# A change to a kernel

A Trainium2 kernel in raw Bass. Each change is traced through the code before it is run; then its result is given, and at the end why.

## The inputs

From the reference program:

~~~python
D_MODEL = 1024
BATCH = 1
SEQ = 256
DEPTH = 1
HEAD_DIM = 64
Q_BLOCK = 128
RMS_EPS = 1e-6
NEG_INF = -1e30
FORCE_SCORE = 1e9
N_BUCKETS = 32
BUCKET_EXACT = 16
BUCKET_MAX_DIST = 2048
A_HEADS = 4
A_CMP_LEN = 32
A_CMP_STRIDE = 16
A_PHI_HIDDEN = 128
A_SEL_BLOCK = 64
A_SEL_TOPK = 16
A_WINDOW = 512
B_GROUPS = ((128, 1), (512, 4), (2048, 16))
B_HEADS_PER_GROUP = 2
B_HEADS = B_HEADS_PER_GROUP * len(B_GROUPS)
C_HEADS = 4
D_HEADS = 4
D_Q_LORA = 256
D_KV_LORA = 128
D_NOPE = 64
D_ROPE = 32
D_VDIM = 64
ROPE_THETA = 10000.0
D_FF = 2816
FFN_CONV_WIDTH = 3
N_BRANCHES = 4
IN_SPLITS = (
    A_HEADS * HEAD_DIM,
    6 * HEAD_DIM,
    3 * A_HEADS,
    3 * B_HEADS * HEAD_DIM,
    3 * C_HEADS * HEAD_DIM,
    C_HEADS,
    D_Q_LORA,
    D_KV_LORA,
    D_ROPE,
)
D_IN = sum(IN_SPLITS)
A_OUT = A_HEADS * HEAD_DIM
B_OUT = B_HEADS_PER_GROUP * HEAD_DIM
C_OUT = C_HEADS * HEAD_DIM
D_OUT = D_HEADS * D_VDIM
DEPTH_2 = 2
CHUNK = 64
N_MEM = 256
EPS = 1e-6
IDX_HEADS = 8
def setup_inputs(seed=0):
    out = dict(first_inputs(seed))
    for name, value in second_inputs(seed + 1).items():
        if name != "x":
            out[name + "_2"] = value
    return out
def setup_inputs(seed=0):
    import zlib
    import numpy as np
    out = dict(_drawn_inputs(seed))
    spreads = {}
    factors = {'mla_q_norm': 3.219,
     'l0_ffn1_norm_2': 7.658,
     'l0_mix_norm_2': 3.895,
     'l0_a_q_norm_2': 8.0,
     'l0_a_k_norm_2': 8.0,
     'l0_idx_k_norm_2': 6.261,
     'l0_b_q_norm_2': 8.0,
     'l0_b_k_norm_2': 8.0,
     'l0_b_lq1_2': 8.0,
     'l0_b_lk1_2': 8.0,
     'l0_b_lq2_2': 21.416,
     'l0_b_subln_2': 8.0,
     'l0_mem_norm_2': 8.0,
     'l0_mem_src_norm_2': 8.0,
     'l0_mem_q_norm_2': 8.0,
     'l0_mem_k_norm_2': 8.0,
     'l0_ffn2_norm_2': 8.0,
     'l1_ffn1_norm_2': 8.0,
     'l1_mix_norm_2': 8.0,
     'l1_c_q_norm_2': 8.0,
     'l1_c_k_norm_2': 8.0,
     'l1_c_rel_bias_2': 4.272,
     'l1_mem_norm_2': 8.0,
     'l1_mem_src_norm_2': 8.0,
     'l1_mem_q_norm_2': 8.0,
     'l1_mem_k_norm_2': 8.0,
     'l1_ffn2_norm_2': 32.293,
     'l0_b_lk2_2': 8.0}
    for name, (base, spread) in spreads.items():
        noise = np.random.default_rng([zlib.crc32(name.encode()), seed]).standard_normal(out[name].shape)
        drawn = base * np.exp(spread * noise) if base else spread * noise
        out[name] = jnp.asarray(drawn.astype(out[name].dtype))
    for name, factor in factors.items():
        out[name] = (out[name] * factor).astype(out[name].dtype)
    return out
~~~

## The kernel

This version passes the check below. Parts that the changes do not touch are left out, as marked.

~~~python
import math
import numpy as np
import concourse.bass as bass
from concourse import mybir
F32 = mybir.dt.float32
F32R = mybir.dt.float32r
ACT = mybir.ActivationFunctionType
ALU = mybir.AluOpType
AX = mybir.AxisListType
P = 128
S = 256
NB = S // P
D = 1024
KT = D // P
# ... lines 15 to 23 left out
LEAD = 2
# ... lines 25 to 39 left out
        self.at, self.n = {}, 0
# ... lines 41 to 46 left out
CONST = Columns(ident=P, upto=P, ones=P, causal=S, cmp_mask=30, cmp_valid=2, cos=2 * 16, sin=2 * 16)
# ... lines 48 to 53 left out
def constants():
    c = np.zeros((P, CONST.n), np.float32)
    p = np.arange(P)
    CONST(c, "ident")[:] = np.eye(P)
# ... lines 58 to 61 left out
    end = np.arange(15) * 16 + 31
    for b in range(NB):
        t = b * P + p
        CONST(c, "cmp_mask")[:, 15 * b:15 * b + 15] = np.where(end[None, :] <= t[:, None], 0, NEG)
        CONST(c, "cmp_valid")[:, b] = t >= end[0]
# ... lines 67 to 84 left out
class Matrix:
    def __init__(self, first, count, width):
        self.first, self.count, self.width = first, count, width
        self.per = SLOT // width
        self.slots = -(-count // self.per)
    def slot(self, i):
        return self.first + i // self.per
    def offset(self, i):
        return i % self.per * self.width
    def ends_slot(self, i):
        return i == self.count - 1 or i % self.per == self.per - 1
# ... lines 96 to 102 left out
def first_in_columns():
    h64 = lambda base, i: list(range(base + 64 * i, base + 64 * i + 64))
    a_q, kv, b, c = 0, 256, 652, 1804
    tiles = []
    for t in range(2):
        tiles += h64(a_q, 2 * t) + h64(a_q, 2 * t + 1)
    tiles += h64(kv, 2) * 2 + h64(kv, 4) * 2 + h64(kv, 0) + h64(kv, 1)
    for base in (b, b + 384):
        for t in range(3):
            tiles += h64(base, 2 * t) + h64(base, 2 * t + 1)
    for base in (c, c + 256):
        for t in range(2):
            tiles += h64(base, 2 * t) + h64(base, 2 * t + 1)
    rows = (h64(kv, 3) + h64(kv, 5) + list(range(640, 652)) + list(range(b + 768, b + 1152))
            + list(range(c + 512, c + 768)) + list(range(2572, 2576)) + list(range(2576, 2992)))
    return tiles, rows
# ... lines 119 to 122 left out
def stream_plan():
# ... lines 124 to 137 left out
    out, first = {}, 0
    for name, count, width in plan:
        out[name] = Matrix(first, count, width)
        first += out[name].slots
    return out, first
def pack_stream(x):
# ... lines 144 to 149 left out
    tiles, rows = first_in_columns()
    pieces = {"in_t": by_chunk(w_in[:, tiles], P), "in_n": by_chunk(w_in[:, rows], HALF)}
# ... lines 152 to 179 left out
    for name, m in plan.items():
        assert len(pieces[name]) == m.count, name
        for i, piece in enumerate(pieces[name]):
            at = m.offset(i)
            out[m.slot(i), :, at:at + piece.shape[1]] = piece
# ... lines 185 to 211 left out
    first = [x[n][0] for n in ("norm_attn_pre", "norm_ffn_pre", "norm_attn_post", "norm_ffn_post")]
# ... lines 213 to 218 left out
NAMES = ["squares_ready", "sums_ready", "means_ready", "roots_ready", "rows_scaled", "tiles_turned",
# ... lines 220 to 222 left out
         "act_step", "dve_step", "sum_step", "rows_turned", "high_turned", "low_turned", "norm_squares",
# ... lines 224 to 228 left out
        self.engine, self.sem, self.n = engine, sem, 0
# ... lines 230 to 233 left out
class Core:
    def __init__(self, nc, stream):
# ... lines 236 to 245 left out
        self.low = self.over("low", [P, RING, SLOT], F32R, raw_at)
        self.high = t("high", [P, RING, SLOT], F32R)
        self.h = t("h", [P, NB, D])
        self.xh = t("xh", [P, KT, S], F32R)
# ... lines 250 to 275 left out
        self.gain = t("gain", [P, 2, D])
# ... lines 277 to 286 left out
        self.ident = CONST(self.const, "ident")
        self.products = self.spare[:, 0:768].rearrange("p (b g h d) -> p b g h d", b=NB, g=3, h=2)
        self.bank = [nc.alloc_psum_tensor(f"bank{i}", [P, HALF], F32) for i in range(8)]
# ... lines 290 to 306 left out
    def split_high(self, act, last):
        for n in range(self.act_next, min(last + LEAD, self.slots - 1) + 1):
            act.wait_ge(self.slot_loaded[n % RING], 16 * (n // RING + 1))
            act.activation(self.high[:, n % RING, :], self.raw[:, n % RING, :], ACT.Copy).then_inc(self.high_split, 1)
            self.act_next = n + 1
    def split_low(self, dve, last):
        for n in range(self.dve_next, min(last + LEAD, self.slots - 1) + 1):
# ... lines 314 to 318 left out
            dve.tensor_tensor(self.low[:, n % RING, :], self.raw[:, n % RING, :],
                              self.high[:, n % RING, :].bitcast(F32), ALU.subtract).then_inc(self.low_split, 1)
            self.dve_next = n + 1
    def piece(self, pe, m, i, width=None):
        if i % m.per == 0:
            pe.wait_ge(self.low_split, m.slot(i) + 1)
        at, r = m.offset(i), m.slot(i) % RING
        cut = slice(at, at + (width or m.width))
        return self.high[:, r, cut], self.low[:, r, cut]
# ... lines 328 to 332 left out
    def wait_output(self, engine, m, i, s, others):
        if m.ends_slot(i):
            engine.wait_ge(self.slot_used, m.slot(i) + 1)
        else:
            engine.wait_ge(s["banks_filled"], others)
def mm3(pe, out, left, right, start, stop):
    (lh, ll), (rh, rl) = left, right
    pe.matmul(out, lh, rh, start=start, stop=False)
    pe.matmul(out, lh, rl, start=False, stop=False)
# ... lines 342 to 350 stand in the diff
    def tensor(self, pe, s):
        pass
    def scalar(self, act, s):
        pass
    def vector(self, dve, s):
# ... lines 356 to 358 left out
class FirstLoads:
    def __init__(self, core, dram):
        self.core, self.dram = core, dram
# ... lines 362 to 364 left out
        rows = self.dram["x"].rearrange("(b p) d -> p b d", p=P)
        sp.dma_start(c.h[:, :, cut], rows[:, :, cut]).then_inc(c.x_loaded[half], 16)
    def left(self, sp):
        c, dram = self.core, self.dram
        n, gains = CONST.at["ident"][1], PARAM.at["gains"][1]
# ... lines 370 to 372 left out
    def tables(self, sp):
        c, dram = self.core, self.dram
        n, gains = CONST.at["ident"][1], PARAM.at["gains"][1]
# ... lines 376 to 380 left out
    def tensor(self, pe, s):
        c = self.core
        pe.wait_ge(c.table_loaded, 48)
        mm(pe, c.bank[4][0:10, 0:TOE], PARAM(c.param, "rel")[0:32], TABLE(self.table, "hot_rel")[0:32],
           True, True).then_inc(s["out_ready"], 1)
        mm(pe, c.bank[5][0:12, 0:TOE], PARAM(c.param, "t5")[0:32], TABLE(self.table, "hot_t5")[0:32],
           True, True).then_inc(s["out_ready"], 1)
# ... lines 388 to 397 left out
        for dst, src in self.pairs:
# ... lines 399 to 407 left out
class Turn(Stage):
    def __init__(self, core, batches, base=0):
        super().__init__(core)
        self.base, self.batches = base, []
# ... lines 412 to 429 left out
        return sum(engine in b for b in self.by[:g + 1])
    def bank(self, g):
        return self.core.bank[self.base + g % 4]
    def turn_rows(self, pe, s, n):
        for g, need, sources, width, kind, dst, gain in self.batches[n][1]:
# ... lines 435 to 441 left out
            for j, src in enumerate(sources):
                last = pe.transpose(self.bank(g)[0:width, j * P:(j + 1) * P], src, self.core.ident)
# ... lines 444 to 447 left out
        for i, src, factor, at in segments:
# ... lines 449 to 456 left out
    def copy_high(self, act, s, n):
        for g, need, sources, width, kind, dst, gain in self.batches[n][1]:
# ... lines 459 to 463 left out
            if gain is None:
                i = act.activation(out, ps, ACT.Copy)
            else:
                i = act.activation(out, ps, ACT.Copy, scale=gain)
# ... lines 468 to 471 left out
        for i, src, factor, at in segments:
# ... lines 473 to 478 left out
        for i, src, factor, at in segments:
# ... lines 480 to 486 left out
        for i, src, factor, at in segments:
# ... lines 488 to 493 left out
    def copy_low(self, dve, s, n):
        for g, need, sources, width, kind, dst, gain in self.batches[n][1]:
# ... lines 496 to 499 left out
            if kind == "pair":
                dve.wait_ge(s["turned_by_act"], self.drained("act", g))
                hi = dst[0].bitcast(F32)
                if gain is None:
# ... lines 504 to 506 left out
            elif gain is None:
# ... lines 508 to 511 left out
    def tensor(self, pe, s):
        for n in range(len(self.batches)):
            self.turn_rows(pe, s, n)
# ... lines 515 to 519 left out
        step = Steps(dve, s["dve_step"])
        for n in range(len(self.batches)):
            self.scale_rows(dve, s, n, step)
            self.copy_low(dve, s, n)
class Source:
# ... lines 525 to 536 stand in the diff
            last = pe.transpose(self.bank(k)[:, b * P:(b + 1) * P], self.rows[:, b, k * P:(k + 1) * P],
                                self.core.ident)
        return last
    def high(self, act, k):
        scale = 1.0 if self.gain is None else self.gain[:, k:k + 1]
        return act.activation(self.dst[0][:, k, :], self.bank(k), ACT.Copy, scale=scale)
    def low(self, dve, k):
        high, low = self.dst[0][:, k, :].bitcast(F32), self.dst[1][:, k, :]
        if self.gain is None:
            return dve.tensor_tensor(low, self.bank(k), high, ALU.subtract)
        return dve.scalar_tensor_tensor(low, self.bank(k), self.gain[:, k:k + 1], high, ALU.mult, ALU.subtract)
    def early_tensor(self, pe, s):
        for k in range(self.early):
            self.turn(pe, k).then_inc(s["next_turned"], 1)
    def early_highs(self, act, s):
        for k in range(self.early):
            act.wait_ge(s["next_turned"], k + 1)
            self.high(act, k).then_inc(s["next_high"], 1)
    def early_lows(self, dve, s):
        for k in range(self.early):
            dve.wait_ge(s["next_high"], k + 1)
# ... lines 558 to 566 stand in the diff
    def row(self, pe, s):
        if not self.norm:
            return
        c = self.core
        pe.wait_ge(s["low_turned"], self.tiles - self.early)
        pe.wait_ge(s["wide_ready"], 1)
        for b in range(NB):
            last = pe.transpose(c.bank[7][:, b * P:(b + 1) * P], c.inv_wide[:, b, :], c.ident)
        last.then_inc(s["wide_turned"], 1)
    def scalar(self, act, s, first=0, end=KT):
        self.highs(act, s, first, end)
        if self.norm:
# ... lines 579 to 585 stand in the diff
        for b in range(NB):
            act.activation(c.xn[:, b, :], self.rows[:, b, :], ACT.Square, accum_out=c.inv[:, b:b + 1])\
               .then_inc(s["norm_squares"], 1)
        act.wait_ge(s["norm_means"], 1)
        act.activation(c.inv[:, 0:2], c.inv[:, 0:2], ACT.Sqrt).then_inc(s["norm_roots"], 1)
    def vector(self, dve, s, factor=1.0, row=False, first=0, end=KT):
        self.lows(dve, s, first, end)
        if self.norm:
            self.vector_norms(dve, s, factor, row)
    def lows(self, dve, s, first=0, end=KT):
        for k in range(max(first, self.early), min(end, self.tiles)):
            dve.wait_ge(s["high_turned"], k - self.early + 1)
            self.low(dve, k).then_inc(s["low_turned"], 1)
    def vector_norms(self, dve, s, factor=1.0, row=False):
        c = self.core
        dve.wait_ge(s["norm_squares"], NB)
        dve.tensor_scalar(c.inv[:, 0:2], c.inv[:, 0:2], 1.0 / D, EPS, ALU.mult, ALU.add).then_inc(s["norm_means"], 1)
        dve.wait_ge(s["norm_roots"], 1)
        dve.reciprocal(c.inv[:, 2:4], c.inv[:, 0:2]).then_inc(s["inverse_ready"], 1)
# ... lines 605 to 614 left out
class ProjectTurned(Stage):
    def __init__(self, core, name, tiles, source, dram, loads, first):
        super().__init__(core)
        self.dram, self.first = dram, first
        self.m, self.tiles, self.source, self.loads = core.plan[name], tiles, source, loads
        self.last = [(t + 1) * KT - 1 for t in range(tiles)]
        self.others = [sum(not self.m.ends_slot(i) for i in self.last[:t + 1]) for t in range(tiles)]
# ... lines 622 to 624 left out
        for rows, n, heads in (("rel_rows", 0, 10), ("t5_rows", 1, 12)):
# ... lines 626 to 629 left out
    def tensor(self, pe, s):
        c = self.core
        for half in range(2):
            self.first.wait_rows(pe, half)
            self.source.tensor(pe, s, half * KT // 2, (half + 1) * KT // 2)
        for t in range(self.tiles):
            if t == 2:
                self.source.row(pe, s)
                self.first.tensor(pe, s)
            if t >= 4:
                pe.wait_ge(s["drained_by_dve"], t - 3)
            for k in range(KT):
                if t == 0:
                    self.source.arrive(pe, s, k)
                i = t * KT + k
                last = mm3(pe, c.bank[t % 4][:, 0:S], c.piece(pe, self.m, i), (c.xh[:, k, :], c.xl[:, k, :]),
                           k == 0, k == KT - 1)
            c.finish_output(last, self.m, i, s)
    def scalar(self, act, s):
        self.source.highs(act, s, 0, KT // 2)
        self.core.split_high(act, -LEAD)
        self.source.highs(act, s, KT // 2)
        self.core.split_high(act, 1 - LEAD)
        self.source.scalar_norms(act, s)
        self.core.split_high(act, self.m.slot(self.last[-1]))
    def vector(self, dve, s):
        c = self.core
        self.source.lows(dve, s, 0, KT // 2)
        c.split_low(dve, -LEAD)
        self.source.lows(dve, s, KT // 2)
        c.split_low(dve, 1 - LEAD)
        self.source.vector_norms(dve, s, row=True)
        for t in range(self.tiles):
            c.split_low(dve, self.m.slot(self.last[t]))
# ... lines 664 to 669 left out
class Project(Stage):
    def __init__(self, core, x, jobs, loads=None, source=None, scale=False, batches=None,
# ... lines 672 to 674 left out
        self.source, self.scale = source, scale
        self.x, self.jobs, self.loads = x, jobs, loads
        self.turn = Turn(core, batches or [None] * len(jobs), base=4)
# ... lines 678 to 688 left out
    def tensor(self, pe, s):
        c = self.core
        xh, xl = self.x
        if self.source:
            self.source.tensor(pe, s)
        for n, (m, i0, kts, width, dst) in enumerate(self.jobs):
            if n >= 2:
                self.rows_there(pe, s, n - 2)
            for j, k in enumerate(kts):
                if self.source and n == 0:
                    self.source.arrive(pe, s, k)
                w = c.piece(pe, m, i0 + j, width)
                for b in range(NB):
                    cut = slice(b * P, (b + 1) * P)
                    last = mm3(pe, c.bank[2 * (n % 2) + b][:, 0:width], (xh[:, k, cut], xl[:, k, cut]), w,
                               j == 0, j == len(kts) - 1)
                if j == len(kts) - 1:
                    c.finish_output(last, m, i0 + j, s)
                else:
                    c.release(last, m, i0 + j)
            if n and self.turn.batches[n - 1][1]:
                self.rows_there(pe, s, n - 1)
                self.turn.turn_rows(pe, s, n - 1)
        if self.turn.batches[-1][1]:
            self.rows_there(pe, s, len(self.jobs) - 1)
            self.turn.turn_rows(pe, s, len(self.jobs) - 1)
    def scalar(self, act, s):
# ... lines 716 to 719 left out
        for n, (m, i0, kts, width, dst) in enumerate(self.jobs):
            c.split_high(act, m.slot(i0 + len(kts) - 1))
            c.wait_output(act, m, i0 + len(kts) - 1, s, self.others[n])
            act.activation(dst[0], c.bank[2 * (n % 2)][:, 0:width], ACT.Copy,
                           scale=c.inv[:, 2:3] if self.scale else 1.0).then_inc(s["drained_by_act"], 1)
            if self.turn.batches[n][0]:
                self.rows_there(act, s, n)
                self.turn.square_rows(act, s, n)
            if n:
                self.turn.copy_high(act, s, n - 1)
        self.turn.copy_high(act, s, len(self.jobs) - 1)
    def vector(self, dve, s):
        c = self.core
        step = Steps(dve, s["dve_step"])
        if self.source:
            self.source.lows(dve, s)
            c.split_low(dve, self.jobs[0][0].slot(self.jobs[0][1]) + 1 - LEAD)
            self.source.vector_norms(dve, s)
        for n, (m, i0, kts, width, dst) in enumerate(self.jobs):
            c.split_low(dve, m.slot(i0 + len(kts) - 1))
            c.wait_output(dve, m, i0 + len(kts) - 1, s, self.others[n])
            ps = c.bank[2 * (n % 2) + 1][:, 0:width]
            if self.scale:
# ... lines 743 to 746 left out
            if self.turn.batches[n][0]:
                self.rows_there(dve, s, n)
                self.turn.scale_rows(dve, s, n, step)
            if n:
                self.turn.copy_low(dve, s, n - 1)
        self.turn.copy_low(dve, s, len(self.jobs) - 1)
class Residual(Stage):
    TAIL = 4
    def __init__(self, core, name, x, kts, factor=1.0, gain=None, loads=None, source=None, store=None):
        super().__init__(core)
        self.source, self.store, self.following = source, store, None
        self.m, self.x, self.kts, self.factor, self.gain, self.loads = core.plan[name], x, kts, factor, gain, loads
        if gain is None:
# ... lines 760 to 764 left out
    def wait_quarter(self, engine, s, n):
        if n < 3:
            engine.wait_ge(s["quarter_done"], n + 1)
        else:
            engine.wait_ge(self.core.slot_used, self.m.slot(self.m.count - 1) + 1)
    def gpsimd(self, pool, s):
# ... lines 771 to 774 left out
        if self.store is not None:
# ... lines 776 to 780 left out
    def tensor(self, pe, s):
        c, m = self.core, self.m
        xh, xl = self.x
        if self.source:
            self.source.tensor(pe, s)
        begin = self.kts - self.TAIL
        for k in range(begin):
            self.input_wait(pe, s, k)
            for half in range(2):
                i = 2 * k + half
                w = c.piece(pe, m, i)
                for b in range(NB):
                    last = mm3(pe, self.quarter(b, half)[1], (xh[:, k, block_cut(b)], xl[:, k, block_cut(b)]), w,
                               k == 0, False)
                c.release(last, m, i)
        for n, (b, half) in enumerate(self.order):
            for k in range(begin, self.kts):
                if n == 0:
                    self.input_wait(pe, s, k)
                i = 2 * k + half
                last = mm3(pe, self.quarter(b, half)[1], (xh[:, k, block_cut(b)], xl[:, k, block_cut(b)]),
                           c.piece(pe, m, i), k == 0, k == self.kts - 1)
                if n == 3:
                    c.release(last, m, i)
            if n < 3:
                last.then_inc(s["quarter_done"], 1)
# ... lines 807 to 812 stand in the diff
        if self.source:
            self.source.arrive(pe, s, k)
    def scalar(self, act, s):
# ... lines 816 to 828 stand in the diff
               .then_inc(s["squares_ready"], 1)
            if half:
                act.wait_ge(s["means_ready"], b + 1)
                act.activation(c.stat[:, 4 + b:5 + b], c.stat[:, 4 + b:5 + b], ACT.Sqrt).then_inc(s["roots_ready"], 1)
    def vector(self, dve, s):
        c = self.core
        last = self.m.slot(self.m.count - 1)
        if self.source:
            self.source.vector(dve, s)
        c.split_low(dve, last + 1 - LEAD)
        if self.gain is not None:
# ... lines 840 to 850 left out
        step = Steps(dve, s["sum_step"])
# ... lines 852 to 868 left out
class Ffn(Residual):
    def __init__(self, core, up, down, source, factor=1.0, gain=None, conv=False, loads=None, store=None):
        super().__init__(core, down, (core.hh, core.hl), FT, factor, gain, loads, store=store)
        self.up, self.conv, self.rows = core.plan[up], conv, source
# ... lines 873 to 875 left out
        self.silu = part(2 * S, 3, S)
        self.mixed = part(2 * S, 3, HALF)
        self.scaled_in = part(2 * S + 3 * HALF, 2, HALF)
    def row_factor(self, b):
# ... lines 880 to 886 stand in the diff
            if f >= 4:
                pe.wait_ge(s["partial_ready" if self.conv else "gates_ready"], f - 3)
            for part in range(2):
# ... lines 890 to 895 stand in the diff
                    c.release(last, self.up, i)
        super().tensor(pe, s)
    def input_wait(self, pe, s, k):
        pe.wait_ge(s["hidden_ready"], k + 1)
    def scalar(self, act, s):
# ... lines 901 to 905 left out
        c.split_high(act, self.up.first)
        for step in range(FT + 1 + late):
            if step < FT:
                c.split_high(act, self.up.first + step + 1)
            if step < FT and self.conv:
# ... lines 911 to 914 left out
                for part, col in ((0, f), (1, FT + f)):
                    last = act.activation(self.mixed[:, f % 3, part * S:(part + 1) * S],
                                          self.scaled_in[:, f % 2, part * S:(part + 1) * S], ACT.Identity,
                                          bias=bias[:, col:col + 1], scale=w[:, 2, col:col + 1])
# ... lines 919 to 924 left out
            if 0 <= step - late - 1 < FT:
                f = step - late - 1
                act.wait_ge(s["gates_ready"], f + 1)
                act.activation(c.hh[:, f, :], self.product[:, f % 2, :], ACT.Copy).then_inc(s["highs_ready"], 1)
        Residual.scalar(self, act, s)
    def vector(self, dve, s):
        c = self.core
        self.rows.lows(dve, s)
        c.split_low(dve, self.up.first + 1 - LEAD)
        self.rows.vector_norms(dve, s, self.factor, row=True)
# ... lines 935 to 938 left out
        for step in range(FT + 2 + late):
# ... lines 940 to 1006 left out
class Merge(Stage):
    TILES = ((0, 1), (2,), (3, 4), (5, 6))
    BANKS = ((4, 5, 6, 7), (2, 3, 0, 1), (4, 5, 6, 7), (2, 3, 0, 1))
    def __init__(self, core, dilated):
        super().__init__(core)
        self.dilated = dilated
        self.source = Source(core, core.o, (core.oh, core.ol), 7, base=2)
# ... lines 1014 to 1020 left out
    def gate(self, pe, first, end):
        c, m = self.core, self.last_gate
        for k in range(first, end):
            w = c.piece(pe, m, k)
            for b in range(NB):
                last = mm3(pe, c.bank[b][:, :], (c.xh[:, k, block_cut(b)], c.xl[:, k, block_cut(b)]), w,
                           k == 0, k == KT - 1)
            c.release(last, m, k)
    def branch(self, pe, s, n):
        c, m, kts = self.core, self.branches[n], self.TILES[n]
        for q in range(4):
# ... lines 1032 to 1038 left out
            else:
                c.release(last, m, m.count - 1)
    def tensor(self, pe, s):
        self.gate(pe, 0, KT // 2)
        pe.wait_ge(s["heads_joined"], 1)
        self.source.tensor(pe, s, 0, 6)
        self.gate(pe, KT // 2, KT - 1)
        self.source.tensor(pe, s, 6)
        self.gate(pe, KT - 1, KT)
        pe.wait_ge(s["low_turned"], self.source.tiles)
        self.branch(pe, s, 0)
        pe.wait_ge(s["gates_ready"], 16)
        self.branch(pe, s, 1)
        pe.wait_ge(s["products_ready"], 4)
        self.branch(pe, s, 2)
        pe.wait_ge(s["products_ready"], 8)
        self.branch(pe, s, 3)
# ... lines 1056 to 1058 left out
    def scalar(self, act, s):
        c = self.core
        m = self.last_gate
        def sigmoid(n, half):
            for b in range(NB):
                if (n, half) == (3, 1):
                    act.activation(gate_value(c, n, half, b), c.bank[b][:, :], ACT.Sigmoid, scale=c.inv[:, 2 + b:3 + b])\
# ... lines 1066 to 1070 left out
        c.split_high(act, m.first)
# ... lines 1072 to 1075 left out
        c.split_high(act, m.first + 1)
        self.source.scalar(act, s, 6)
        sigmoid(0, 1)
        c.split_high(act, self.branches[0].first)
# ... lines 1080 to 1082 left out
        act.wait_ge(c.slot_used, m.slot(KT - 1) + 1)
        sigmoid(3, 1)
        c.split_high(act, self.branches[3].first)
    def vector(self, dve, s):
        c = self.core
        def product(n, q):
# ... lines 1089 to 1092 left out
            else:
                dve.wait_ge(c.slot_used, m.slot(m.count - 1) + 1)
# ... lines 1095 to 1098 left out
        self.source.vector(dve, s, first=0, end=6)
        c.split_low(dve, self.last_gate.first + 1)
        self.source.vector(dve, s, first=6)
# ... lines 1102 to 1121 left out
class Unit:
    def __init__(self, q, k, v, parts, scale, dv, finish, cols, bias=None, minus=False, extra=None):
        self.q, self.k, self.v, self.parts, self.scale, self.dv = q, k, v, parts, scale, dv
        self.finish, self.cols, self.bias, self.minus, self.extra = finish, cols, bias, minus, extra
        self.n, self.nk = len(q), sum(parts)
class Attention(Stage):
    def __init__(self, core, units, select=None, loads=None, fill=0):
# ... lines 1129 to 1138 left out
        bank = self.core.bank[self.SCORE_BANKS[i % 3]]
        return bank[:, :].rearrange("p (n k) -> p n k", n=2)[:, 0:u.n, 0:u.nk]
    def tensor(self, pe, s):
        c, units = self.core, self.units
        def score(i):
            u = units[i]
            if i >= 3:
                pe.wait_ge(s["logits_ready" if units[i - 3].bias is not None else "probs_ready"], i - 2)
            ps = self.scores(i)
            for j in range(u.n):
                last = mm(pe, ps[:, j, :], u.q[j], u.k[j], True, True)
            last.then_inc(s["scores_ready"], 1)
        def turn(i):
            u = units[i]
            pe.wait_ge(s["probs_ready"], i + 1)
            if i >= 2:
                pe.wait_ge(s["probs_copied"], i - 1)
            for j in range(u.n):
                for t, size in enumerate(u.parts):
                    at = (j * len(u.parts) + t) * P
                    last = pe.transpose(c.bank[2 + i % 2][0:size, at:at + P],
                                        c.prob[:, i % 4, j, t * P:t * P + size], c.ident)
            last.then_inc(s["probs_turned"], 1)
        def value(i):
            u = units[i]
            pe.wait_ge(s["probs_copied"], i + 1)
            if i >= 2:
                pe.wait_ge(s["out_taken"], i - 1)
            for j in range(u.n):
                for t, size in enumerate(u.parts):
                    last = mm(pe, c.bank[4 + i % 2][:, j * u.dv:(j + 1) * u.dv],
                              c.prob_t[0:size, i % 2, j * len(u.parts) + t, :], u.v[j][t],
                              t == 0, t == len(u.parts) - 1)
            last.then_inc(s["out_ready"], 1)
        for i in range(min(3, len(units))):
            score(i)
        keep_clock(pe, c, self.fill)
        for i in range(len(units) + 1):
            if i < len(units):
                turn(i)
            if i + 3 < len(units):
                score(i + 3)
            if i:
                value(i - 1)
    def scalar(self, act, s):
        c, units = self.core, self.units
        c.split_high(act, -LEAD)
        def exp(i):
# ... lines 1187 to 1190 left out
            for j in range(u.n):
                dst = c.prob[:, i % 4, j, 0:u.nk]
                src, scale = (dst, 1.0) if u.bias is not None else (self.scores(i)[:, j, :], u.scale)
                col = u.cols.start + j * (u.cols.step or 1)
                last = act.activation(dst, src, ACT.Exp, bias=c.nmax[:, col:col + 1],
                                      scale=scale, accum_out=c.den[:, col:col + 1])
            last.then_inc(s["probs_ready"], 1)
        exp(0)
        for i, u in enumerate(units):
# ... lines 1200 to 1204 left out
            size, tiles = u.parts[0], u.n * len(u.parts)
            act.activation(c.prob_t[0:size, i % 2, 0:tiles, :],
                           c.bank[2 + i % 2][0:size, 0:tiles * P].rearrange("p (n q) -> p n q", q=P),
                           ACT.Copy).then_inc(s["probs_copied"], 1)
    def vector(self, dve, s):
        c, units = self.core, self.units
        step = Steps(dve, s["dve_step"])
        def logits(i):
# ... lines 1213 to 1217 left out
            if u.bias is None:
                step(dve.tensor_reduce(c.nmax[:, u.cols], ps, AX.X, ALU.max, negate=True))
                dve.tensor_scalar(c.nmax[:, u.cols], c.nmax[:, u.cols], u.scale, None, ALU.mult)\
# ... lines 1221 to 1223 left out
            step(dve.scalar_tensor_tensor(t, ps, u.scale, u.bias, ALU.mult, ALU.subtract if u.minus else ALU.add))
            if u.extra is not None:
# ... lines 1226 to 1243 left out
class Fill:
    BANK = 5
    def __init__(self, core, groups, x):
        self.core, self.groups, self.x = core, groups, x
    def first_blocks(self, g):
        return sum(b < NB - 1 for _, _, b, _, _ in self.groups[:g + 1])
    def last_slot(self, g):
        m, i0, b, place, factor = self.groups[g]
        return m.slot(i0 + KT - 1)
    def arrive(self, pe, s, g, k):
        pass
    def tensor(self, pe, s, g):
        if g >= len(self.groups):
            return
        c = self.core
        m, i0, b, place, factor = self.groups[g]
        xh, xl = self.x
        if g:
            pe.wait_ge(s["fill_stored"], g)
        for k in range(KT):
            self.arrive(pe, s, g, k)
            w = c.piece(pe, m, i0 + k)
            last = mm3(pe, c.bank[self.BANK][:, :], (xh[:, k, block_cut(b)], xl[:, k, block_cut(b)]), w,
                       k == 0, k == KT - 1)
            if b == NB - 1:
                c.release(last, m, i0 + k)
        if b < NB - 1:
            last.then_inc(s["fill_summed"], 1)
    def split_high(self, act, g):
        if g < len(self.groups):
            self.core.split_high(act, self.last_slot(g) + self.groups[g][2] - NB + 1)
# ... lines 1275 to 1277 left out
    def store(self, act, s, g):
# ... lines 1279 to 1281 left out
        m, i0, b, place, factor = self.groups[g]
# ... lines 1283 to 1286 left out
        act.activation(place, c.bank[self.BANK][:, :], ACT.Copy, scale=factor).then_inc(s["fill_stored"], 1)
class Paired(Attention):
    SCORE_BANKS = (0, 1, 6, 7)
    OUT_BANK = 4
    def __init__(self, core, units, fill, select=None, loads=None):
# ... lines 1292 to 1295 left out
        bank = self.core.bank[self.SCORE_BANKS[i % 4]]
# ... lines 1297 to 1299 left out
        at = i % 2 * S
        return self.core.bank[self.OUT_BANK][:, at:at + u.n * u.dv]
    def tensor(self, pe, s):
        c, units = self.core, self.units
        def score(i):
            if i >= 4:
                pe.wait_ge(s["logits_ready"], i - 2)
            for j in range(2):
                for n, u in enumerate(units[i:i + 2]):
                    if j < u.n:
                        last = mm(pe, self.scores(i + n)[:, j, :], u.q[j], u.k[j], True, True)
                        if j == u.n - 1:
                            last.then_inc(s["scores_ready"], 1)
        def turn(i):
            u = units[i]
            pe.wait_ge(s["probs_ready"], i + 1)
            if i >= 2:
                pe.wait_ge(s["probs_copied"], i - 1)
            for j in range(u.n):
                for t, size in enumerate(u.parts):
                    at = (j * len(u.parts) + t) * P
                    last = pe.transpose(c.bank[2 + i % 2][0:size, at:at + P],
                                        c.prob[:, i % 4, j, t * P:t * P + size], c.ident)
            last.then_inc(s["probs_turned"], 1)
        def value(i):
            u = units[i]
            pe.wait_ge(s["probs_copied"], i + 1)
            if i >= 2:
                pe.wait_ge(s["out_taken"], i - i % 2)
            for j in range(u.n):
                for t, size in enumerate(u.parts):
                    last = mm(pe, self.out(i)[:, j * u.dv:(j + 1) * u.dv],
                              c.prob_t[0:size, i % 2, j * len(u.parts) + t, :], u.v[j][t],
                              t == 0, t == len(u.parts) - 1)
            last.then_inc(s["out_ready"], 1)
        score(0)
        score(2)
        self.groups.tensor(pe, s, 0)
        for i in range(0, len(units) + 2, 2):
            if i < len(units):
                turn(i)
                turn(i + 1)
            if i + 4 < len(units):
                score(i + 4)
            if i:
                value(i - 2)
                value(i - 1)
            self.groups.tensor(pe, s, i // 2 + 1)
    def scalar(self, act, s):
        c, units = self.core, self.units
        c.split_high(act, -LEAD)
# ... lines 1351 to 1360 left out
        def copy(i):
# ... lines 1362 to 1365 left out
            size, tiles = u.parts[0], u.n * len(u.parts)
            act.activation(c.prob_t[0:size, i % 2, 0:tiles, :],
                           c.bank[2 + i % 2][0:size, 0:tiles * P].rearrange("p (n q) -> p n q", q=P),
                           ACT.Copy).then_inc(s["probs_copied"], 1)
        self.groups.split_high(act, 0)
# ... lines 1371 to 1373 left out
        for i in range(0, len(units), 2):
# ... lines 1375 to 1379 left out
            self.groups.split_high(act, i // 2 + 1)
            self.groups.store(act, s, i // 2 + 1)
    def vector(self, dve, s):
        c, units = self.core, self.units
        step = Steps(dve, s["dve_step"])
        def logits(i):
# ... lines 1386 to 1390 left out
            step(dve.scalar_tensor_tensor(t, self.scores(i), u.scale, u.bias, ALU.mult,
                                          ALU.subtract if u.minus else ALU.add))
            if u.extra is not None:
# ... lines 1394 to 1414 left out
def scaled(core, dst, factor=None, add=False):
    def finish(dve, step, u, ps):
        r = core.rden[:, u.cols]
        step(dve.reciprocal(r, core.den[:, u.cols]))
        if factor is not None:
# ... lines 1420 to 1430 left out
class Compress(Stage):
# ... lines 1432 to 1447 left out
    def blocks(self, pe, first, end):
        c = self.core
        for l in range(first, end):
            c.piece(pe, self.m, l)
            w = c.raw[:, self.m.slot(l) % RING, self.m.offset(l):self.m.offset(l) + P]
            last = mm(pe, c.bank[0][:, 0:32], w, self.x[:, l, :], l == 0, l == 31)
            c.release(last, self.m, l)
    def tensor(self, pe, s):
        c = self.core
        self.fill.tensor(pe, s, 0)
        pe.wait_ge(s["inputs_ready"], 1)
        self.blocks(pe, 0, 16)
        pe.wait_ge(s["partial_ready"], 1)
        upto, ones = CONST(c.const, "upto"), CONST(c.const, "ones")
        mm(pe, c.bank[2][:, 0:4], upto, self.lf[:, 0, :], True, True)
        mm(pe, c.bank[2][:, 4:8], ones, self.lf[:, 0, :], True, False)
        mm(pe, c.bank[2][:, 4:8], upto, self.lf[:, 1, :], False, True).then_inc(s["scores_ready"], 1)
        for h in range(4):
            ps = c.bank[3 + h // 2][:, (h % 2) * S:(h % 2 + 1) * S]
            mm(pe, ps[:, 0:P], self.spread[:, 0, h, :], upto, True, True)
            mm(pe, ps[:, P:S], self.spread[:, 0, h, :], ones, True, False)
            last = mm(pe, ps[:, P:S], self.spread[:, 1, h, :], upto, False, True)
        last.then_inc(s["scores_ready"], 1)
        self.blocks(pe, 16, 32)
        pe.wait_ge(s["gates_ready"], 1)
        mm(pe, c.bank[7][:, 0:16], PARAM(c.param, "w2k"), self.g[:, 0, :], True, True)
        mm(pe, c.bank[6][0:16, 0:DH], self.g[:, 1, :], PARAM(c.param, "w2v"), True, True).then_inc(s["out_ready"], 1)
    def scalar(self, act, s):
        c = self.core
        step = Steps(act, s["act_step"])
        act.wait_ge(s["sums_ready"], 1)
        step(act.activation(self.t2, self.t1, ACT.Abs))
        step(act.activation(self.t2, self.t2, ACT.Exp, scale=-1.0))
# ... lines 1481 to 1485 left out
        c.split_high(act, self.m.first + self.m.slots - 1)
# ... lines 1487 to 1491 left out
        step = Steps(dve, s["dve_step"])
        step(dve.memset(c.xn[:, 1, :], 0.0))
        for rows, at in ((slice(0, DH), 0), (slice(DH, P), 16)):
# ... lines 1495 to 1529 left out
class Rope(Turn):
# ... lines 1531 to 1533 left out
    def tensor(self, pe, s):
        self.fill.tensor(pe, s, 0)
        super().tensor(pe, s)
    def scalar(self, act, s):
        self.core.split_high(act, self.core.plan["phi"].first - 1)
# ... lines 1539 to 1542 left out
        step = Steps(dve, s["dve_step"])
# ... lines 1544 to 1564 left out
class Dilated(Stage):
    def __init__(self, core, kept_products, base):
        super().__init__(core)
        c = core
        cut = slice(base, base + 12)
# ... lines 1570 to 1582 left out
        step = Steps(dve, s["dve_step"])
# ... lines 1584 to 1609 left out
class Select(Stage):
# ... lines 1611 to 1619 left out
    def tensor(self, pe, s):
        c = self.core
        for i, (b, pair) in enumerate(self.units):
            nk = (b + 1) * P
            if i >= 2:
                pe.wait_ge(s["probs_ready"], i - 1)
            for j, h in enumerate(pair):
                last = mm(pe, c.bank[i % 2][:, j * S:j * S + nk], self.q(h)[:, b * P:(b + 1) * P],
                          self.k(h)[:, 0:nk], True, True)
            last.then_inc(s["scores_ready"], 1)
    def scalar(self, act, s):
        c = self.core
        for i, (b, pair) in enumerate(self.units):
# ... lines 1633 to 1637 left out
            act.activation(self.relu[:, i % 2, :, 0:nk], ps, ACT.Relu, scale=DH ** -0.5)\
# ... lines 1639 to 1641 left out
        step = Steps(dve, s["dve_step"])
# ... lines 1643 to 1674 left out
        step = Steps(dve, s["dve_step"])
# ... lines 1676 to 1693 left out
def first_units(c, compress):
# ... lines 1695 to 1717 left out
    base = 2 * len(units)
    for b in range(NB):
        nk, parts = (b + 1) * P, [P] * (b + 1)
        keys, qs = slice(0, nk), block_cut(b)
        for heads in ((0, 2), (1, 3), (4,), (5,)):
# ... lines 1723 to 1727 left out
            units.append(Unit(q, k, v, parts, DH ** -0.5, DH, kept(c, dst),
                              slice(base + 6 * b + heads[0], base + 6 * b + heads[-1] + 1, 2),
                              rel[:, slice(4 + heads[0], 4 + heads[-1] + 1, 2), S - nk:S]))
    at = base + 12
# ... lines 1732 to 1750 left out
    return units, base
def head_batch(c, at, width, t0, gain, head=DH):
    segments, groups = [], []
    for b in range(NB):
        rows = c.u[:, b, at:at + width]
# ... lines 1756 to 1768 left out
    both = (keys[0] + queries[0], keys[1] + [(g[0] + NB, *g[1:]) for g in queries[1]])
# ... lines 1770 to 1786 left out
def out_turn(c, tiles, gain=None, segments=()):
# ... lines 1788 to 1798 left out
def first_mixer(c, dram, first):
# ... lines 1800 to 1804 left out
        for tile, rows, g in ((0, q[:, 0:P], "mla_q"), (1, q[:, P:2 * P], "mla_q"), (2, kv, "mla_kv")):
# ... lines 1806 to 1811 left out
    st = [ProjectTurned(c, "in_t", 15, Source(c, c.h, x, gain="attn_pre", norm=True), dram,
                        Loads(spread(dram["rel_rows"], dram["rel_wide"])), first),
          Project(c, x, jobs,
                  Loads((c.bias[:, 0:10, :], toeplitz(dram["rel_wide"], 10)),
                        (c.gain[:, 0, :], dram_row(dram, "attn_post")), (c.gain[:, 1, :], dram_row(dram, "ffn_post"))),
                  scale=True, batches=[None, (segments, groups), None])]
# ... lines 1818 to 1820 left out
        for n, at in enumerate((1200, 2608)):
# ... lines 1822 to 1830 left out
    units, base = first_units(c, compress)
# ... lines 1832 to 1900 left out
    rows = lambda gain: Source(c, c.h, x, gain=gain, norm=True)
# ... lines 1902 to 1915 left out
        after = [(c.bias[:, 0:16, :], toeplitz(dram["band_wide"], 16))] if layer == 0 else []
# ... lines 1917 to 1926 left out
    core = Core(nc, dram["stream"])
    first = FirstLoads(core, dram)
# ... lines 1929 to 1933 left out
        engine.nop(nofuse=True)
# ... lines 1935 to 1988 left out
~~~

## The check

Each version is built for the chip and then run in the instruction-level simulator with its race detector on. The run must end, and the outputs must be finite and agree with the reference within bounds. A version can fail by a data race, a semaphore race, a deadlock, NaN or inf, wrong values, a read of memory that it has not written, or a refusal by the build. The simulator fills memory that was never written with NaN and refuses most reads of bytes that still belong to an earlier tile.

## Change 1, to the kernel above

~~~diff
--- before.py
+++ after.py
@@ -342,9 +342,9 @@
     return pe.matmul(out, ll, rh, start=False, stop=stop)
 def mm(pe, out, left, right, start, stop):
     return pe.matmul(out, left, right, start=start, stop=stop)
-def keep_clock(pe, core, n):
+def keep_clock(pe, core, n, bank=7):
     for _ in range(n):
-        pe.matmul(core.bank[7][:, 0:S], core.xh[:, 0, 0:P], core.xh[:, 0, :], start=True, stop=True)
+        pe.matmul(core.bank[bank][:, 0:S], core.xh[:, 0, 0:P], core.xh[:, 0, :], start=True, stop=True)
 class Stage:
     def __init__(self, core):
         self.core = core
@@ -525,12 +525,14 @@
     def __init__(self, core, rows, dst, tiles=KT, gain=None, norm=False, base=2):
         self.core, self.rows, self.dst, self.tiles, self.norm = core, rows, dst, tiles, norm
         self.banks = {0: (0, 1, 2, 3), 4: (4, 5, 6, 7), 2: (4, 5, 6, 7, 2, 3)}[base]
-        self.early = 0
+        self.early, self.paired = 0, base == 0 and tiles == KT
         n = ROWS.index(gain) * KT if gain else None
         self.gain = PARAM(core.param, "gains")[:, n:n + KT] if gain else None
     def begin_early(self):
         self.early, self.banks = 4, tuple(range(8))
     def bank(self, k):
+        if self.paired:
+            return self.core.bank[self.banks[k // 2]][:, k % 2 * S:(k % 2 + 1) * S]
         return self.core.bank[self.banks[k % len(self.banks)]][:, 0:S]
     def turn(self, pe, k):
         for b in range(NB):
@@ -558,9 +560,16 @@
             self.low(dve, k).then_inc(s["next_low"], 1)
     def tensor(self, pe, s, first=0, end=KT):
         for k in range(max(first, self.early), min(end, self.tiles)):
-            if k >= len(self.banks):
+            if k >= len(self.banks) and not self.paired:
                 pe.wait_ge(s["low_turned"], k - len(self.banks) + 1)
-            self.turn(pe, k).then_inc(s["rows_turned"], 1)
+            last = self.turn(pe, k)
+            if not self.paired or k % 2:
+                last.then_inc(s["rows_turned"], 1)
+    AHEAD = 4
+    def begin(self, pe, s):
+        self.tensor(pe, s, 0, self.early + self.AHEAD)
+    def next(self, pe, s, k):
+        self.tensor(pe, s, k + self.early + self.AHEAD, k + self.early + self.AHEAD + 1)
     def arrive(self, pe, s, k):
         if k >= self.early:
             pe.wait_ge(s["low_turned"], k - self.early + 1)
@@ -579,7 +588,7 @@
             self.scalar_norms(act, s)
     def highs(self, act, s, first=0, end=KT):
         for k in range(max(first, self.early), min(end, self.tiles)):
-            act.wait_ge(s["rows_turned"], k - self.early + 1)
+            act.wait_ge(s["rows_turned"], k // 2 + 1 if self.paired else k - self.early + 1)
             self.high(act, k).then_inc(s["high_turned"], 1)
     def scalar_norms(self, act, s):
         c = self.core
@@ -807,6 +816,8 @@
             if n == 2 and self.following:
                 pe.wait_ge(s["rows_added"], 2)
                 self.following.early_tensor(pe, s)
+        if self.gain is not None:
+            keep_clock(pe, c, 24, 0)
     def row_factor(self, b):
         return self.factor
     def input_wait(self, pe, s, k):
@@ -816,13 +827,16 @@
         c = self.core
         if self.source:
             self.source.scalar(act, s)
-        c.split_high(act, self.m.slot(self.m.count - 1))
         if self.gain is None:
+            c.split_high(act, self.m.slot(self.m.count - 1))
             if self.following:
                 self.following.early_highs(act, s)
             return
+        c.split_high(act, self.m.slot(self.m.count - 1) + 1 - LEAD)
         act.activation(c.stat[:, 8:9], c.ident[:, 0:1], ACT.Sqrt)
         for n, (b, half) in enumerate(self.order):
+            if n == 2:
+                c.split_high(act, self.m.slot(self.m.count - 1))
             cut, ps = self.quarter(b, half)
             self.wait_quarter(act, s, n)
             act.activation(c.square[:, b, cut], ps, ACT.Square, accum_out=c.stat[:, 2 * b + half:2 * b + half + 1])\
@@ -880,7 +894,7 @@
         return self.core.inv[:, 4 + b:5 + b]
     def tensor(self, pe, s):
         c = self.core
-        self.rows.tensor(pe, s)
+        self.rows.begin(pe, s)
         for f in range(FT):
             if f == 1:
                 self.rows.row(pe, s)
@@ -890,6 +904,7 @@
                 for k in range(KT):
                     if f == 0 and part == 0:
                         self.rows.arrive(pe, s, k)
+                        self.rows.next(pe, s, k)
                     i = (2 * f + part) * KT + k
                     last = mm3(pe, c.bank[f % 4][:, part * S:(part + 1) * S], c.piece(pe, self.up, i),
                                (c.xh[:, k, :], c.xl[:, k, :]), k == 0, k == KT - 1)
~~~

### Trace

1. Hunks in order.
- `keep_clock` takes a bank, default 7.
- `Source` gains `paired` (base 0 and 8 tiles). `bank(k)` then gives half `k % 2` of `banks[k // 2]`.
- `Source.tensor` drops the recycling wait for paired and increments `rows_turned` only on odd k. `begin` and `next` are new.
- `highs` waits `k // 2 + 1` when paired.
- `Residual.tensor` ends with 24 dummy matmuls into bank 0 when `gain` is set.
- `Residual.scalar` with gain splits to `last + 1 - LEAD` first, and the rest at n == 2.
- `Ffn.tensor` calls `begin`, then `next` inside the f = 0, part 0 loop.

2. `keep_clock` in Attention passes three arguments, so it still uses bank 7. That closes at once.

3. Paired counts. PE turns tiles 0 and 1 into columns 0:256 and 256:512 of bank 0, then tiles 2 and 3 into bank 1, up to 6 and 7 in bank 3. Each transpose is [128,128] fp32, so a bank holds 2 x 256 fp32 = 2 KiB, which fits. `rows_turned` reaches 4 in total. ACT waits 1,1,2,2,3,3,4,4. The increment sits on the last transpose of tile 1, and matmuls complete in order on PE, so tile 0 is also done. No half of a bank is written for two tiles in the call, so dropping the recycling wait loses nothing. Transposes do not accumulate here, so a second transpose clearing bits in the bank does no harm.

4. Does PE write a paired bank while another engine reads it? ACT starts on bank 0 only after both halves are written, and PE has moved to bank 1. DVE follows through `high_turned`. PE against readers is closed by `if not self.paired or k % 2`.

5. Do ACT and DVE read one bank together? ACT runs `high(0)`, increments, and goes on to `high(1)`, for which `rows_turned` >= 1 already holds. DVE wakes at `high_turned` >= 1 and runs `low(0)`. Both then read bank 0, in disjoint columns. Before the change tile 1 was in another bank. The PSUM page states that two engines on one bank and quadrant collide on the chip, reads against reads included. In memory terms nothing is written, so there is no data race and values are unaffected; whether the check's detector counts two reads is not shown. This is a real open risk, present only if some source is built with base 0 and 8 tiles; those constructor lines are left out.

6. Could a consumer's matmul hit a paired bank still being drained? `arrive(0)` needs only `low_turned` >= 1, while tile 1 still lives in bank 0. In Ffn, f = 0 writes bank 0, so a paired source there would collide. The printed constructor `rows = lambda gain: Source(c, c.h, x, gain=gain, norm=True)` uses base 2, giving `paired` False. Project writes banks 0 and 1 in job 0, and Merge builds base 2. ProjectTurned's printed source is also base 2. A base 0 source fits Residual, whose quarters then must lie elsewhere; the `quarter` lines are left out. `early_tensor` writes banks 0 to 3 at n == 2, while quarters 2 and 3 are still unread, which puts those two quarters in 4 to 7.

7. Ffn with early = 0. `begin` calls `tensor(0, 4)`: tiles 0..3 go to banks 4,5,6,7. Trip k = 0: `arrive` waits `low_turned` >= 1, `next` turns tile 4 into bank 2. k = 1: tile 5 into bank 3. k = 2: tile 6, `k >= 6`, waits `low_turned` >= 1 and reuses bank 4, already satisfied by `arrive(2)`. k = 3: tile 7, waits 2, bank 5. k = 4..7: range(8, 8) or beyond, empty. All 8 tiles are turned. The accumulating f = 0 group is in bank 0, so transposes in 2 to 5 do not clear its bits.

8. Is there a cycle? DVE finishes `self.rows.lows` before its own `split_low` in this stage. Tile 7 is turned only after PE has issued pieces 0, 1 and 2, and each slot's first piece waits `low_split`. A slot holds at least one 512 column piece, so at least four 128 column pieces: pieces 0..3 lie in slot `up.first`. With a gained Residual before it, DVE's `c.split_low(dve, last + 1 - LEAD)` covers up to `last + 1`, which is `up.first`; ACT's new first split covers the same. PE therefore passes pieces 0..2 and reaches tile 7. `arrive(3)` needs tile 3, already turned. No cycle.

9. Early = 4. `begin` gives `tensor(0, 8)`, tiles 4..7 in banks 4..7, exactly the old set. `next` asks for tiles 8 and up, empty. `begin_early` replaces `banks` without touching `paired`; a base 2 follower stays unpaired, so its banks remain one tile each. `row` uses bank 7 after `low_turned` >= tiles - early, with every turn already issued at f == 1.

10. Residual's split order. ACT first covers slots to `last + 1`, so every slot PE needs for the quarters exists. At n == 1 (b = 0, half 1 if the gained order is block first; the line is left out) ACT waits `means_ready` >= 1. Could DVE be waiting for high slot `last + 2` before giving that mean? DVE's printed split also stops at `last + 1`; its later split is in left-out lines. Its being limited already suggests that the remainder comes later, but the printed lines do not settle it. At n == 2 ACT waits for the load of `last + 2`. PE's quarters wait for nothing of ACT's squares in the gained case, so slot releases proceed and the load arrives.

11. The 24 dummy matmuls. They write bank 0, columns 0:256, with start and stop set. In Ffn, PE has passed `hidden_ready` for all k, so up products in banks 0..3 have been consumed. In a Residual with a source, every `arrive` has passed, so all lows of banks 0..3 are drained. Could they overwrite early turns of a follower? `early_highs` is called only under `self.gain is None`, so a gained stage having a follower would already lack its highs. Quarters in 4..7 are not touched.

12. Operands: `xh` is F32R on both sides, [128,128] by [128,256], as in the existing use. Earlier projections have written it. The next Source's ACT writes to `xh` wait for `rows_turned`, incremented by PE after the dummies, and PE completes matmuls in order. Whether `c.square` shares bytes with `xh` is in left-out lines.

13. Weighing. Counts, slots and bank reuse close in the printed code. The riskiest new access is the pair of concurrent reads in step 5, which would show as a bank conflict if reads are counted; a DVE split placed early would be a deadlock. The riskiest access against a writer, bank 0 reuse by the dummies, is closed by `pe.wait_ge(s["hidden_ready"], k + 1)` and `arrive`. The forecast is a pass, with the bank conflict as the main alternative.

Verdict before the run: it passes the check (chance of passing: 66 in 100).

### Result

The version failed with a data race.

~~~text
PsumBankConflict: PSUM bank conflict (core 0): DVE READ(bank0) and the earlier Activation READ(bank0) both use PSUM bank 0, partitions 0-31, and nothing orders them: the earlier instruction is Activation instruction #195 and engine DVE is only synchronized with Activation instructions through #194.
Prior Instruction I-11667 : ACT Activation wait:S[rows_turned_odd]>=1 out=[dt.float32r@xh_53_set+256:[[2048, 128], [1, 256]]] in=[dt.float32@bank0_set+256:[[512, 128], [1, 256]], 0, 1, 0] func=ActivationFunctionType.Copy  update:S[high_turned_odd]++1
Current Instruction I-14113 : DVE TensorTensor wait:S[high_turned_odd]>=1 out=[dt.float32r@xl_54_set:[[2048, 128], [1, 256]]] in=[dt.float32@bank0_set:[[512, 128], [1, 256]], dt.float32@xh_53_set:[[2048, 128], [1, 256]]] op=AluOpType.subtract  update:S[low_turned_odd]++1
~~~

## Trying a fix

Step 5 found this: DVE's low of tile 0, released by `high_turned_odd` >= 1, meets Activation #195, the high of tile 1, in bank 0. DVE must wait for both highs of a bank. `early_lows` would make the same slip for a paired source, so `begin_early` now clears `paired`.

~~~diff
--- before.py
+++ after.py
@@ -530,5 +530,5 @@
         self.gain = PARAM(core.param, "gains")[:, n:n + KT] if gain else None
     def begin_early(self):
-        self.early, self.banks = 4, tuple(range(8))
+        self.early, self.banks, self.paired = 4, tuple(range(8)), False
     def bank(self, k):
         if self.paired:
@@ -604,5 +604,5 @@
     def lows(self, dve, s, first=0, end=KT):
         for k in range(max(first, self.early), min(end, self.tiles)):
-            dve.wait_ge(s["high_turned"], k - self.early + 1)
+            dve.wait_ge(s["high_turned"], k // 2 * 2 + 2 if self.paired else k - self.early + 1)
             self.low(dve, k).then_inc(s["low_turned"], 1)
     def vector_norms(self, dve, s, factor=1.0, row=False):
~~~

DVE now waits for 2,2,4,4,6,6,8,8, so ACT has left a bank before DVE reads it. ACT's highs wait only for PE, which turns all paired tiles without waiting, so no cycle arises. An early source keeps one tile per bank, as before the change. What remains is a second fault hidden by this one: the split order in `Residual`, whose DVE side is partly left out, or the dummy matmuls into bank 0. Chance of passing: 80 in 100.

The patched version passed the check.

The run confirms the reordered drains (the patched version was not run on a chip). The patch cures the fault: ACT has left a bank before DVE reads it. It gives up overlapping a bank's first `low` with its second `high`, while the packing stays. No printed line shows that a paired source calls `begin_early`, so its edit is not proven by the pass.

## Why change 1 failed

The rule is in the Trainium skill's PSUM page: two engines may not access one bank in one quadrant together, reads and disjoint columns included. Before the change `k % len(self.banks)` put tiles 0 and 1 in different banks, so `high(1)` and `low(0)` could overlap. A chip would be harmed where the reads overlap: the page reports PSUM_COLLISION, status 1004 and mostly wrong data for colliding readers (this kernel not run on a chip).

The trace in hindsight. Step 5 found the exact pair and called it an open risk, but it played it down: "in memory terms nothing is written, so there is no data race and values are unaffected". On a chip that does not hold: the PSUM page it cites says that colliding readers mostly get wrong data, and the result reports the bank conflict as a data race. The step left it open whether two reads count, and step 13 then ranked a pass above it.

Two printed lines leave `high(1)` and `low(0)` of a paired source unordered: `act.wait_ge(s["rows_turned"], k // 2 + 1 if self.paired else k - self.early + 1)` and `dve.wait_ge(s["high_turned"], k - self.early + 1)`. Step 5 also leaned on the base 0 constructor being left out, although a branch written for `base == 0 and tiles == KT` pointed to such a source; ACT's read of `bank0_set+256` in the message shows that one is built.

The second candidate in steps 10 and 13, a deadlock over the later DVE split, did not occur, and neither did the fault from the dummy matmuls that the try named: the patched version leaves `Residual` as change 1 made it and passes. The count of four increments in step 3 stands.

To carry over. When a change packs two tiles into one PSUM bank, check every pair of accesses by two different engines to that bank in the same quadrant, reads against reads included. Each such pair must be ordered, either way round; a wait that covers only the access to the same columns does not order the others.
